# A change to a kernel

A Trainium2 kernel in raw Bass. Each change is traced through the code before it is run; then its result is given, and at the end why.

## The inputs

From the reference program:

~~~python
D_MODEL = 1024
BATCH = 1
SEQ = 256
DEPTH = 2
CHUNK = 64
HEAD_DIM = 64
D_POOL = D_MODEL // 4
POOL_WINDOWS = (2, 4, 8, 16)
N_POOL_GROUPS = len(POOL_WINDOWS)
POOL_GROUP = D_POOL // N_POOL_GROUPS
D_CHUNK = 3 * D_MODEL // 8
N_CHUNK_HEADS = D_CHUNK // HEAD_DIM
LEFT_CHUNKS = 8
BAND = (LEFT_CHUNKS + 1) * CHUNK
REL_CLIP = 128
D_SB = D_MODEL - D_POOL - D_CHUNK
N_SB_HEADS = D_SB // HEAD_DIM
SB_BLOCK = 128
D_IN = D_POOL + 3 * D_CHUNK + 3 * D_SB
D_FF = ((8 * D_MODEL // 3 + 127) // 128) * 128
N_EXPERTS = 8
TOP_K = 2
D_FF_EXPERT = D_FF
N_DENSE = (DEPTH + 1) // 2
N_MOE = DEPTH // 2
ALPHA = (2.0 * DEPTH) ** 0.25
BETA = (8.0 * DEPTH) ** -0.25
LN_EPS = 1e-5
RMS_EPS = 1e-6
NEG_INF = -1e30
GRID_W = 64
BLOCK = 128
NA_HEADS = 8
NA_ROW_K = 8
NA_COL_K = 16
SW_Q_HEADS = 8
SW_KV_HEADS = 2
SW_WINDOW = 128
DIFF_HEADS = 4
N_BRANCH = 3
BRANCH_W = 512
D_FF_2 = 2816
ROPE_THETA = 10000.0
EPS = 1e-6
NEG = -1e30
A_W = NA_HEADS * HEAD_DIM
B_QW = SW_Q_HEADS * HEAD_DIM
def setup_inputs(seed=0):
    out = dict(first_inputs(seed))
    for name, value in second_inputs(seed + 1).items():
        if name != "x":
            out[name + "_2"] = value
    return out
def setup_inputs(seed=0):
    import zlib
    import numpy as np
    out = dict(_drawn_inputs(seed))
    spreads = {}
    factors = {'pool_scale': 3.155, 'sw_sink_2': 8.0, 'diff_lambda_k1_2': 4.998, 'ffn2_post_g_2': 2.706}
    for name, (base, spread) in spreads.items():
        noise = np.random.default_rng([zlib.crc32(name.encode()), seed]).standard_normal(out[name].shape)
        drawn = base * np.exp(spread * noise) if base else spread * noise
        out[name] = __import__('jax').numpy.asarray(drawn.astype(out[name].dtype))
    for name, factor in factors.items():
        out[name] = (out[name] * factor).astype(out[name].dtype)
    return out
~~~

## The kernel

This version passes the check below. Parts that the changes do not touch are left out, as marked.

~~~python
import math
from contextlib import ExitStack
import numpy as np
import concourse.bass as bass
from concourse import mybir
F32 = mybir.dt.float32
F32R = mybir.dt.float32r
I32 = mybir.dt.int32
BF16 = mybir.dt.bfloat16
ALU = mybir.AluOpType
ACT = mybir.ActivationFunctionType
AX_X = mybir.AxisListType.X
P = 128
D = 1024
# ... lines 15 to 17 left out
HD = 64
N_LAYERS = 2
FF = 2816
FCH = 256
N_FCH = FF // FCH
# ... lines 23 to 89 left out
class Chunk:
    def __init__(self, half, rest):
        self.half, self.rest = half, rest
    def at(self, base):
        return self.half * 2 + (self.rest + base)
    def turns(self, first):
        return self.half + (self.rest // 2 + first)
    def next(self, n=1):
        return Chunk(self.half, self.rest + n)
class Expert:
    def __init__(self, index, odd):
        self.index, self.odd = index, odd
# ... lines 102 to 104 left out
def program(nc, a, out):
    with ExitStack() as ctx:
        def sb(name, shape, dt=F32):
            return ctx.enter_context(nc.sbuf_tensor(name, shape, dt))
        def sem(name):
            return ctx.enter_context(nc.semaphore(name))
        with nc.sbuf_tensor("x_hi", [P, TT, D], F32R) as x_hi, \
                nc.sbuf_tensor("kept", [P, 2 * FCH], F32) as _, \
                nc.sbuf_tensor("x_lo", [P, TT, D], F32R) as x_lo, \
                nc.sbuf_tensor("y_hi", [P, D], F32R) as y_hi, \
                nc.sbuf_tensor("y_lo", [P, D], F32R) as y_lo:
            pass
# ... lines 117 to 121 left out
        with nc.sbuf_tensor("mixb", [P, TT, 3072], F32) as mixb:
            pass
        with nc.sbuf_tensor("lo_b", [P, 2, 2048], F32R) as lo_b:
            pass
        raw_b = sb("raw_b", [P, 2, 2048])
        hi_b = sb("hi_b", [P, 2048], F32R)
        x = sb("x", [P, TT, D])
        uT_hi = sb("uT_hi", [P, KD, S], F32R)
        uT_lo = sb("uT_lo", [P, KD, S], F32R)
        hT_hi = sb("hT_hi", [P, 4, S], F32R)
        hT_lo = sb("hT_lo", [P, 4, S], F32R)
# ... lines 133 to 138 stand in the diff
        mask = sb("mask", [P, TT, S])
        ident = sb("ident", [P, P])
        rope = sb("rope", [P, 2, TT, HD])
        pre_g = sb("pre_g", [P, 3 * N_LAYERS * KD])
# ... lines 143 to 181 left out
        hi_c = x_hi[:, :, :].rearrange("p t d -> p (t d)")
# ... lines 183 to 185 left out
        def places(which):
            return tp[:, which // 2, 8 * which:8 * which + 8]
# ... lines 188 to 192 left out
        pp = ctx.enter_context(nc.psum_tensor("pp", [P, TT, 512], F32))
        tp = ctx.enter_context(nc.psum_tensor("tp", [P, 2, 512], F32))
# ... lines 195 to 201 left out
        s_earlylo = sem("s_earlylo")
        s_al = [sem("s_al0"), sem("s_al1")]
        s_bl = [sem("s_bl0"), sem("s_bl1")]
        s_ahi = sem("s_ahi")
# ... lines 206 to 211 stand in the diff
        s_pp = sem("s_pp")
        s_ppa = sem("s_ppa")
        s_ppv = sem("s_ppv")
        s_acc = [sem("s_acc0"), sem("s_acc1")]
# ... lines 216 to 309 left out
        def ffn_walk(eng, experts, a_side, b_side, head, tail):
            head()
            if experts == 1:
# ... lines 313 to 315 left out
                with eng.Fori(0, (N_FCH - 5) // 2) as i:
                    for r in range(2):
                        both(a_side, b_side, Chunk(i, 2 + r), e, i * 2 + (r + 3), e, i * 2 + (r + 2))
                for j in range(N_FCH - 3, N_FCH - 1):
                    both(a_side, b_side, Chunk(0, j), e, j + 1, e, j)
                tail(Chunk(0, N_FCH - 1), e, N_FCH - 1)
                return
            def expert(e, half, rest, following):
                for r in range(4):
                    both(a_side, b_side, Chunk(half, rest + r), e, r + 1, e, r)
                pairs = (N_FCH - 5) // 2 if following else (N_FCH - 5) // 2 - 1
                with eng.Fori(0, pairs) as i:
                    for r in range(2):
                        both(a_side, b_side, Chunk(i + half, rest + 4 + r), e, i * 2 + (r + 5), e, i * 2 + (r + 4))
                if not following:
                    for j in range(N_FCH - 3, N_FCH - 1):
                        both(a_side, b_side, Chunk(half, rest + j), e, j + 1, e, j)
                if following:
                    both(a_side, b_side, Chunk(half, rest + N_FCH - 1), following, 0, e, N_FCH - 1)
            expert(Expert(0, 0), 0, 0, Expert(1, 1))
            with eng.Fori(0, experts // 2 - 1) as ep:
                odd, even = Expert(ep * 2 + 1, 1), Expert(ep * 2 + 2, 0)
                expert(odd, ep * N_FCH, N_FCH, even)
                expert(even, ep * N_FCH, 2 * N_FCH, Expert(ep * 2 + 3, 1))
            final_half = (experts // 2 - 1) * N_FCH
            expert(Expert(experts - 1, 1), final_half, N_FCH, None)
            tail(Chunk(final_half, 2 * N_FCH - 1), Expert(experts - 1, 1), N_FCH - 1)
# ... lines 343 to 348 left out
        def units_in(kind, it):
            before, between, behind, items = UNITS[kind]
            return before + between + behind if it is None else sum(items[it])
        def halves_in(kind, it):
            before, between, behind, items = HALVES[kind]
            return before + between + behind if it is None else sum(items[it])
# ... lines 355 to 358 left out
        def is_last_rows(e, j):
            return is_last(e) and isinstance(j, int) and j == N_FCH - 1
        def both(a_side, b_side, c, ea, ja, eb, jb):
            a_side(c.next(), ea, ja)
            b_side(c, eb, jb)
        @block.sync
        def _(sp):
            n = Tally()
            sp.dma_start(ident[:, :], a["c_ident"]).then_inc(s_xin[0], 16)
            sp.dma_start(x[:, 0, :], a["x"][0, 0:P, :]).then_inc(s_xin[0], 16)
            sp.dma_start(raw_a[:, 0, 0:2048], a["w_in"][0][:, 0:2048]).then_inc(s_early, 16)
            sp.dma_start(x[:, 1, :], a["x"][0, P:2 * P, :]).then_inc(s_xin[1], 16)
            sp.dma_start(raw_a[:, 0, 2048:4096], a["w_in"][0][:, 2048:4096]).then_inc(s_al[0], 16)
            n["a"] = 1
            n["b"], n["bu"] = 1, 2
            def weight(src):
                slot, w = n["a"] % 2, src.shape[1]
                if n["a"] >= 2:
                    sp.wait_ge(s_alo, n["a"] - 1)
                for j in range(2):
                    cs = slice(j * w // 2, (j + 1) * w // 2)
                    sp.dma_start(raw_a[:, slot, cs], src[:, cs]).then_inc(s_al[slot], 16)
                n["a"] += 1
            def gate_up(weights, slot, e, j):
                for g in range(2):
                    sp.dma_start(raw_a[:, slot, g * 2048:(g + 1) * 2048],
                                 weights[0][bass.ds(e * P, P), bass.ds(j * 4096 + g * 2048, 2048)]) \
                      .then_inc(s_al[slot], 16)
            def first(weights, j):
                sp.wait_ge(s_alo, n["a"] - 1)
                gate_up(weights, n["a"] % 2, 0, j)
                n["a"] += 1
            def ffn(weights, experts, earlier, ahead=None):
                a0, b0, bu0 = n["a"] - 2, n["b"] - 1, n["bu"]
                if earlier:
                    sp.wait_ge(s_acc[1], earlier)
# ... lines 395 to 400 stand in the diff
                    sp.dma_start(raw_b[:, slot, :], weights[1][bass.ds(e * P, P), bass.ds(j * 2048, 2048)]) \
                      .then_inc(s_bl[slot], 16)
                def expert(e, half, odd, last):
                    with sp.Fori(0, (N_FCH - 3) // 2) as i:
                        for r in range(2):
                            side_a(Chunk(i + half, odd + r), e, i * 2 + (r + 2))
                            side_b(Chunk(i + half, odd + r), e, i * 2 + r)
                    side_a(Chunk(half + 4, odd), e, N_FCH - 1)
                    side_b(Chunk(half + 4, odd), e, N_FCH - 3)
# ... lines 410 to 418 stand in the diff
                        c = Chunk(half + 4, odd + 1 + r)
                        if not last:
                            side_a(c, e + 1, r)
                        elif ahead:
                            ahead(r)
                        side_b(c, e, N_FCH - 2 + r)
                if experts == 1:
                    expert(0, 0, 0, True)
                else:
                    with sp.Fori(0, experts // 2 - 1) as ep:
                        expert(ep * 2, ep * N_FCH, 0, False)
                        expert(ep * 2 + 1, ep * N_FCH + 5, 1, False)
                    expert(experts - 2, (experts // 2 - 1) * N_FCH, 0, False)
                    expert(experts - 1, (experts // 2 - 1) * N_FCH + 5, 1, True)
                n["b"] += experts * N_FCH
                n["bu"] += experts * N_FCH - 1
# ... lines 435 to 449 left out
            for l in range(N_LAYERS):
# ... lines 451 to 458 left out
                sp.wait_ge(s_mixed, 2 * (l + 1))
                ffn(ffn2[l], 1, 5 + 3 * l, (lambda j: first(ffn1[l + 1], j)) if l + 1 < N_LAYERS else None)
            for tt in range(TT):
                sp.wait_ge(s_x, TT * 3 * N_LAYERS + tt + 1)
                sp.dma_start(out[0, tt * P:(tt + 1) * P, :], x[:, tt, :]).then_inc(s_out, 16)
            sp.wait_ge(s_out, 32)
        @block.tensor
        def _(pe):
# ... lines 467 to 473 left out
            def group(srcs, value, bank=None):
                if bank is None:
                    bank = n["g"] % 2
                    n["g"] += 1
                if bank_free[bank] is not None:
                    pe.wait_ge(*bank_free[bank])
                for dst, src in srcs:
                    mm = nc.tensor.transpose(tp[:, bank, dst:dst + P], src, ident[:, :])
# ... lines 482 to 493 left out
            def transpose_rows(src, beside=None, both_now=False, at=4, idle=0):
# ... lines 495 to 604 left out
            def ffn(experts, sparse=False, ahead=False):
                a0, b0, g0, lo0, ppv0 = n["a"], n["b"], n["g"], n["lo"], n["ppv"]
                tiles = 1 if sparse else TT
                def gate_up(c, e, j):
                    slot = (a0 + c.rest) % 2
                    pe.wait_ge(s_alo, c.at(a0 + 1))
# ... lines 611 to 631 left out
                def turn(c):
                    bank = (g0 + c.rest) % 2
                    pe.wait_ge(s_ppv, c.half * 4 + (2 * c.rest + 2 + ppv0))
                    pe.wait_ge(s_tlo, c.at(lo0 - 1))
                    for kk in range(2):
                        for tt in range(tiles):
                            at = (kk * tiles + tt) * P
# ... lines 639 to 641 left out
                def enter(c):
                    pe.wait_ge(s_blo, c.at(b0 + 1))
                    pe.wait_ge(s_tlo, c.at(lo0 + 1))
                def part(c, kk, tt, e, j, halves=(0, 1)):
# ... lines 646 to 649 left out
                    hb = hi_c if slot and not sparse or is_last_rows(e, j) and sparse else hi_b
# ... lines 651 to 667 left out
                def side_b(c, e, j):
                    if not sparse and isinstance(j, int) and j == 0 and is_first(e):
                        pe.wait_ge(s_accfree, n["acc"])
                    if experts == 1 and isinstance(j, int) and j == N_FCH - 2:
                        enter(c)
                        part(c, 0, 0, e, j)
                        turn(c.next())
                        part(c, 0, 1, e, j)
                        part(c, 1, 0, e, j)
                        return
                    if sparse and is_last(e) and isinstance(j, int) and j == N_FCH - 2:
                        enter(c)
                        part(c, 0, 0, e, j)
                        turn(c.next())
                        part(c, 1, 0, e, j).then_inc(s_bused, 1)
                        return
                    down(c, e, j).then_inc(s_bused, 1)
                    turn(c.next())
                    if not sparse or not isinstance(j, int):
                        return
                    if j == 1 and not is_first(e):
                        pe.wait_ge(s_ylo, e.index)
                        scatter(0, 2 * (1 - e.odd), 1 - e.odd).then_inc(s_scat, 1)
                    if j == 2 and not is_first(e):
                        pe.wait_ge(s_merged, e.index * 2)
                        scatter(1, 2 * (1 - e.odd), 1 - e.odd).then_inc(s_scat, 1)
                    if j == 3 and not is_last(e):
                        pe.wait_ge(s_merged, e.index * 2 + 1)
                        gather(Expert(None, 1 - e.odd), e.index + 2)
                def tail(c, e, j):
                    if sparse:
# ... lines 699 to 704 left out
                        for h in range(2):
                            pe.wait_ge(s_ylo, experts + h)
                            if h == 0:
                                pe.wait_ge(s_merged, 2 * experts - 1)
# ... lines 709 to 712 left out
                    for tt in range(TT):
                        if experts == 1 and tt == 1:
                            part(Chunk(c.half, c.rest - 1), 1, 1, e, j - 1).then_inc(s_bused, 1)
# ... lines 716 to 734 left out
            def attend(kind, src, between, behind, item):
# ... lines 736 to 751 left out
                def qk(m):
# ... lines 753 to 759 left out
                    turned = qkT[base:base + HD, (tq0 + m // 2) % 2, :]
# ... lines 761 to 828 left out
            def mixer():
                n["unit"] = 0
                fill_free[:] = pp_free
                turned, evicted = {}, {}
                def units(count):
                    for _ in range(count):
# ... lines 835 to 841 left out
                        if what == "out":
                            bank, ks, cs = half, range(4), slice(512 * half, 512 * half + 512)
                            pe.wait_ge(s_tlo, turned[tt])
# ... lines 845 to 884 left out
                def sw_item(it, part):
                    if it < TT and part == 0:
                        pe.wait_ge(s_o, turned["na"])
                        turn(rows, OUT_AT["na"], it)
                    units(UNITS["sw"][3][it][part])
                def diff_item(it, part):
                    if it < TT and part == 0:
                        pe.wait_ge(s_o, turned["sw"])
# ... lines 893 to 925 left out
            def first_mixer(i):
                n["worked"] = n["out"] = 0
                fill_free[:] = pp_free
                turned = {}
                def halves(count):
                    for _ in range(count):
                        tt, part = n["worked"] // 2 % 2, n["worked"] % 2
                        if n["worked"] % 4 == 0 and (i or n["worked"]):
                            slot[0] = take_a()
                        elif i == 0 and n["worked"] == 0:
                            pe.wait_ge(s_earlylo, 1)
                            slot[0] = 0
                        elif i == 0 and n["worked"] == 1:
                            take_a()
                        n["worked"] += 1
                        if part == 0 and fill_free[tt] is not None:
                            pe.wait_ge(*fill_free[tt])
                        wait_tile(tt)
                        wh = hi_a[:, slot[0], :].rearrange("p (k n) -> p k n", k=KD)
                        wl = lo_a[:, slot[0], :].rearrange("p (k n) -> p k n", k=KD)
                        ts = slice(tt * P, (tt + 1) * P)
                        mm = products(pp[:, tt, :], range(4 * part, 4 * part + 4), ts, lambda k: wh[:, k, :],
                                      lambda k: wl[:, k, :])
                        if part:
                            mm.then_inc(s_fill, 1)
                            n[("fea", "fev")[tt]] += 1
                            fill_free[tt] = ((s_fea, n["fea"]), (s_fev, n["fev"]))[tt]
                def out_piece():
                    tt, h = n["out"] // 2, n["out"] % 2
                    if n["out"] == 0:
                        slot[0] = take_a()
                    n["out"] += 1
                    pe.wait_ge(*fill_free[h])
                    pe.wait_ge(s_tlo, turned[tt, 0])
                    wh = hi_a[:, slot[0], :].rearrange("p (k n) -> p k n", k=4)
                    wl = lo_a[:, slot[0], :].rearrange("p (k n) -> p k n", k=4)
                    ts, cs = slice(tt * P, (tt + 1) * P), slice(512 * h, 512 * h + 512)
                    for k in range(4):
                        mm = split3(pp[:, h, :], uT_hi[:, k, ts], uT_lo[:, k, ts], wh[:, k, cs], wl[:, k, cs],
                                    k == 0, k == 3)
                    mm.then_inc(s_fill, 1)
                    n["fev"] += 1
                    fill_free[h] = (s_fev, n["fev"])
                def out_rest():
# ... lines 970 to 972 left out
                    for tt in range(TT):
                        pe.wait_ge(s_tlo, turned[tt, 4])
# ... lines 975 to 1026 left out
                def sb_item(it, part):
# ... lines 1028 to 1119 left out
            pe.sem_inc(s_bused, 2)
# ... lines 1121 to 1139 left out
        def _(act):
# ... lines 1141 to 1143 left out
            landed_b = [0, 0]
            def hi_chunk_a(freed=None):
# ... lines 1146 to 1150 left out
                nc.scalar.activation(hi_a[:, slot, :], raw_a[:, slot, :], ACT.Copy).then_inc(s_ahi, 1)
                n["a"] += 1
            def hi_tile(tt, gained=False):
                for g in range(2):
# ... lines 1155 to 1159 left out
                    else:
                        act.wait_ge(s_tps, n["g"])
                        src = tp[:, (n["g"] - 1) % 2, :]
                    nc.scalar.activation(uT_hi[:, 4 * g:4 * g + 4, tt * P:(tt + 1) * P],
                                         src.rearrange("p (k s) -> p k s", k=4), ACT.Copy).then_inc(s_thi, 1)
            def hi_turned(tt):
                n["g"] += 1
                act.wait_ge(s_tps, n["g"])
                nc.scalar.activation(hT_hi[:, :, tt * P:(tt + 1) * P], tp[:, 0, :].rearrange("p (k s) -> p k s", k=4),
                                     ACT.Copy).then_inc(s_thi, 1)
            def hi_halves(size=4096):
# ... lines 1171 to 1173 left out
                for part in range(2):
                    cs = slice(part * size // 2, (part + 1) * size // 2)
                    nc.scalar.activation(hi_a[:, slot, cs], raw_a[:, slot, cs], ACT.Copy) \
# ... lines 1177 to 1186 left out
            def gathered(odd, count):
                act.wait_ge(s_gath, count)
                nc.scalar.activation(put(odd), pp[:, 1, 0:S], ACT.Copy)
                nc.scalar.activation(uT_hi[:, :, odd * P:(odd + 1) * P].rearrange("p (b k) s -> p b k s", b=2),
                                     acc[:, 2 * odd:2 * odd + 2, :].rearrange("p b (k s) -> p b k s", s=P), ACT.Copy) \
                  .then_inc(s_ghi, 1)
            def gathered_opening():
                for h in range(2):
                    act.wait_ge((s_gathfront, s_gath)[h], 1)
                    nc.scalar.activation(uT_hi[:, 4 * h:4 * h + 4, 0:P],
                                         acc[:, h, :].rearrange("p (k s) -> p k s", s=P), ACT.Copy) \
                      .then_inc((s_ghifront, s_ghi)[h], 1)
                nc.scalar.activation(put(0), pp[:, 1, 0:S], ACT.Copy)
            def split_y(odd):
                nc.scalar.activation(y_hi[:, :].rearrange("p (h c) -> p h c", h=2), acc[:, 2 * odd:2 * odd + 2, :],
                                     ACT.Copy).then_inc(s_yhi, 1)
            def split_y_half(odd, h):
                nc.scalar.activation(y_hi[:, 512 * h:512 * h + 512], acc[:, 2 * odd + h, :], ACT.Copy) \
                  .then_inc(s_yhi, 1)
            def ffn(experts, final=False, sparse=False, scaled=False):
                a1, b0, g0, pp0, bu0 = n["a"], n["b"], n["g"], n["pp"], n["bu"]
                tiles = 1 if sparse else TT
                last = experts * N_FCH - 1
                base, base_b = list(landed), list(landed_b)
                def hi_next(c, part):
                    if final and isinstance(c.half, int) and c.at(0) >= last - 1:
                        return
                    slot = (a1 + c.rest) % 2
                    if part == 0:
                        act.wait_ge(s_al[slot], c.turns(0) * 32 + (base[slot] + 32))
                    cs = slice(part * 2048, (part + 1) * 2048)
                    nc.scalar.activation(hi_a[:, slot, cs], raw_a[:, slot, cs], ACT.Copy) \
                      .then_inc((s_ahalf, s_ahi)[part], 1)
# ... lines 1220 to 1224 left out
                          .then_inc(s_ppa, TT // tiles)
                def hi_hidden(c):
                    slot = (b0 - 1 + c.rest) % 2
                    act.wait_ge(s_tps, c.at(g0 + 1))
# ... lines 1229 to 1246 stand in the diff
                    if scaled:
                        n["pre"] += 1
                        act.wait_ge(s_pre, n["pre"])
                    body(Chunk(0, 0), Expert(0, 0), None)
                def body(c, e, j):
# ... lines 1252 to 1264 stand in the diff
                        last_rows(c)
                        silu(c, (1,))
                        hi_hidden(c)
                        hi_next(c, 0)
# ... lines 1269 to 1275 stand in the diff
                        split_y(1 - e.odd)
                    if sparse and isinstance(j, int) and j == 4 and not is_last(e):
                        gathered(1 - e.odd, e.index + 2)
                def tail(c, e, j):
                    if sparse:
# ... lines 1281 to 1293 stand in the diff
                n["g"] += k
                n["pp"] += 2 * k
            def squares(srcs, unused=None):
                for src, col, b, scale in srcs:
# ... lines 1298 to 1300 left out
                    if unused is None:
# ... lines 1302 to 1333 left out
            def attend(kind, between, behind, item, turned=None):
# ... lines 1335 to 1338 left out
                def pair():
                    n["g"] += 1
                    act.wait_ge(s_tps, n["g"])
                    nc.scalar.activation(qkT[:, n["qkT"] % 2, :], tp[:, 0, :], ACT.Copy).then_inc(s_qkT, 1)
# ... lines 1343 to 1348 left out
                def copy_pT(it):
# ... lines 1350 to 1353 left out
                    nc.scalar.activation(pT[:, I % 2, :, :].rearrange("p k s -> p (k s)"), acc[:, 2 + I % 2, :],
                                         ACT.Copy).then_inc(s_pte, 1)
# ... lines 1356 to 1362 left out
                for it in range(items):
                    if kind != "sb":
                        copy_pT(it)
                    if turned and it < TT:
                        turned(it)
# ... lines 1368 to 1386 left out
            def mixer(l):
# ... lines 1388 to 1391 left out
                def units(count):
                    for _ in range(count):
# ... lines 1394 to 1398 left out
                        if what == "in" and u == 1:
                            dst, c0 = projected(which)
# ... lines 1401 to 1414 left out
                def mix(kind, behind, gates=None, turned=None):
# ... lines 1416 to 1426 left out
                    attend(kind, lambda: units(UNITS[kind][1]), behind, item, turned)
# ... lines 1428 to 1444 left out
            def first_mixer(i):
                n["worked"] = 0
                def halves(count):
                    for _ in range(count):
                        m, tt, part = n["worked"] // 4, n["worked"] // 2 % 2, n["worked"] % 2
                        n["worked"] += 1
                        if part:
                            n["fill"] += 1
                            act.wait_ge(s_fill, n["fill"])
                            if tt == 0:
                                nc.scalar.activation(rows[:, 0, 512 * m:512 * (m + 1)], pp[:, 0, :], ACT.Copy) \
                                  .then_inc(s_fea, 1)
                def turned(tt, k0, src):
                    n["g"] += 1
                    act.wait_ge(s_tps, n["g"])
                    nc.scalar.activation(uT_hi[:, k0:k0 + 4, tt * P:(tt + 1) * P],
                                         src.rearrange("p (k s) -> p k s", k=4), ACT.Copy).then_inc(s_thi, 1)
# ... lines 1462 to 1464 left out
                def work(kind, it, part):
                    todo = HALVES[kind][3][it][part]
                    if part == 0 and it in FIRST_SPLIT[kind]:
                        halves(FIRST_SPLIT[kind][it])
                        todo -= FIRST_SPLIT[kind][it]
                        hi_halves()
                    halves(todo)
                def chunk_item(it, part):
                    work("chunk", it, part)
                    if it == 5 and part == 0:
                        act.wait_ge(s_pla, i + 1)
                        nc.scalar.activation(sums, pp[0:64, :, :], ACT.Copy).then_inc(s_plb, 1)
                def sb_item(it, part):
                    work("sb", it, part)
                    if it == 4 and part == 0:
                        hi_halves()
# ... lines 1481 to 1487 stand in the diff
                        turned(0, 0, tp[:, 0, :])
                        turned(1, 0, pp[:, 0, :])
                halves(4)
                hi_halves()
                halves(HALVES["chunk"][0] - 4)
                attend("chunk", lambda: halves(HALVES["chunk"][1]), lambda: halves(HALVES["chunk"][2]), chunk_item)
                attend("sb", lambda: halves(HALVES["sb"][1]), lambda: halves(HALVES["sb"][2]), sb_item)
                act.wait_ge(s_o, n["item"])
                branch(2, 640, 1024)
                for tt in range(TT):
                    turned(tt, 4, tp[:, tt, :])
# ... lines 1499 to 1519 left out
            nc.scalar.activation(hi_a[:, 0, 0:2048], raw_a[:, 0, 0:2048], ACT.Copy).then_inc(s_ahalf, 1)
# ... lines 1521 to 1523 left out
            nc.scalar.activation(hi_a[:, 0, 2048:4096], raw_a[:, 0, 2048:4096], ACT.Copy).then_inc(s_ahi, 1)
            hi_tile(1)
            for i in range(N_LAYERS):
                if i == 0:
                    hi_halves()
                    act.wait_ge(s_rt, 16)
                    nc.scalar.activation(rt_parts[:, :, 0, :], rt[:, :].rearrange("p (k e) -> p k e", k=KD), ACT.Copy) \
# ... lines 1531 to 1534 left out
                for tt in range(TT):
                    norm_squares(tt)
                    if i == 1 and tt == 1:
                        nc.scalar.activation(x_hi[:, 0, :], x[:, 0, :], ACT.Copy).then_inc(s_xhi, 1)
                    hi_tile(tt)
                n["acc"] -= 1
                if i == 1:
                    nc.scalar.activation(x_hi[:, 1, :], x[:, 1, :], ACT.Copy).then_inc(s_xhi, 1)
                out_chunk(True)
                n["acc"] += 1
                if i == 1:
# ... lines 1546 to 1551 left out
                    start, landed_start, landed_b_start = Tally(n), list(landed), list(landed_b)
# ... lines 1553 to 1558 left out
                    landed_b[:] = landed_b_start
                    with act.If(full > 0):
                        act.wait_ge(s_glo, 1)
                        for g in range(4):
                            act.wait_ge(s_back, g + 1)
                            nc.scalar.activation(uT_hi[:, g % 2 * 4:g % 2 * 4 + 4, g // 2 * P:(g // 2 + 1) * P],
                                                 tp[:, g % 2, :].rearrange("p (k s) -> p k s", k=4), ACT.Copy) \
# ... lines 1566 to 1604 left out
        def _(dve):
# ... lines 1606 to 1618 left out
            def gained_tile(which):
                for g in range(2):
# ... lines 1621 to 1623 left out
                    nc.vector.tensor_tensor(pT[:, g, :, :].rearrange("p k s -> p (k s)").rearrange("p (k s) -> p k s", k=4),
                                            tp[:, (n["g"] - 1) % 2, :].rearrange("p (k s) -> p k s", k=4),
                                            pre_g[:, cs].unsqueeze(2).to_broadcast([P, 4, P]), ALU.mult) \
                      .then_inc(s_gained, 1)
            def lo_tile(tt, gained=False):
                for g in range(2):
# ... lines 1630 to 1634 left out
                    src = pT[:, g, :, :].rearrange("p k s -> p (k s)") if gained else tp[:, (n["g"] - 1) % 2, :]
                    nc.vector.tensor_tensor(uT_lo[:, ks, ts], src.rearrange("p (k s) -> p k s", k=4),
                                            uT_hi[:, ks, ts].bitcast(F32), ALU.subtract).then_inc(s_tlo, 1)
            def lo_turned(tt):
# ... lines 1639 to 1642 left out
                nc.vector.tensor_tensor(hT_lo[:, :, ts], tp[:, 0, :].rearrange("p (k s) -> p k s", k=4),
# ... lines 1644 to 1666 left out
            def write_pick(e, count):
                for tt in range(TT):
                    ins = nc.vector.tensor_scalar(pick(e.odd)[:, tt * P:(tt + 1) * P], slot_ids,
                                                  slot_of[:, tt, bass.ds(count, 1)], None, ALU.is_equal)
# ... lines 1671 to 1695 left out
            def merge(tt, bank, e):
                dve.wait_ge(s_merged, e * 2 + 1)
                o = merged[:, tt, :].rearrange("p (h c) -> p h c", h=2)
                nc.vector.scalar_tensor_tensor(out=o, in0=acc[:, bank:bank + 2, :],
                                               scalar=gates[:, tt, bass.ds(e, 1)], in1=o, op0=ALU.mult,
# ... lines 1701 to 1706 stand in the diff
                    for c, part in left:
                        lo_next(c, part)
                def lo_next(c, part):
                    if final and isinstance(c.half, int) and c.at(0) >= N_FCH - 2:
                        return
                    slot = (a1 + c.rest) % 2
                    dve.wait_ge((s_ahalf, s_ahi)[part], c.at((half0, a1)[part] + 1))
# ... lines 1714 to 1718 left out
                def hidden(c, e, which=range(tiles)):
                    for tt in which:
# ... lines 1721 to 1725 left out
                        elif experts == 1 or sparse:
                            ins = nc.vector.tensor_tensor(o, s, u, ALU.mult)
                        else:
                            ins = nc.vector.scalar_tensor_tensor(out=o, in0=s,
                                                                 scalar=gates[:, tt, bass.ds(e.index, 1)],
                                                                 in1=u, op0=ALU.mult, op1=ALU.mult)
                        ins.then_inc(s_ppv, TT // tiles)
                def turned(c):
                    slot = (b0 + c.rest) % 2
                    dve.wait_ge(s_thi, c.at(hi0 + 1))
                    ks = slice(slot, slot + 1) if sparse else slice(2 * slot, 2 * slot + 2)
                    nc.vector.tensor_tensor(hT_lo[:, ks, :].rearrange("p k s -> p (k s)"),
# ... lines 1738 to 1748 stand in the diff
                        wait_pre()
                    body(Chunk(0, 0), Expert(0, 0), None)
                def merge_before(tt, e):
                    dve.wait_ge(s_scat, e.index * 2 + (tt - 1))
# ... lines 1753 to 1759 stand in the diff
                        return
                    if experts == 1 and isinstance(j, int) and j == N_FCH - 1:
                        hidden(c, e, (0,))
                        lo_b_rows(c)
                        hidden(c, e, (1,))
                        turned(c)
                        lo_next(c, 0)
                        left.append((c, 1))
                        return
                    else:
# ... lines 1770 to 1776 stand in the diff
                        lo_next(c, 1)
                    if sparse and isinstance(j, int):
                        if j == 0:
                            split_y(1 - e.odd, e.index)
# ... lines 1781 to 1784 left out
                        if j == 4 and is_last(e):
                            dve.wait_ge(s_merged, 2 * experts - 1)
# ... lines 1787 to 1789 left out
                def tail(c, e, j):
                    if sparse:
                        for h in range(2):
                            split_y_half(e.odd, experts + h, h)
                        dve.wait_ge(s_merged, 2 * experts)
                        left.extend([(c, 0), (c, 1)])
                ffn_walk(dve, experts, body, lambda c, e, j: None, head, tail)
                k = experts * N_FCH
# ... lines 1798 to 1803 stand in the diff
                n["ppa"] += 2 * k
                return rest
            def norm_sum(tt, sparse=False, factor=ALPHA):
                bank = 2 - 2 * tt if sparse else 2 * tt
# ... lines 1808 to 1833 left out
            def layer_norm(sparse=False, which=None, factor=ALPHA, routed=False):
                n["acc"] += 1
                n["ss"] += 2 if which is None else 4
                gained = which is not None
# ... lines 1838 to 1866 left out
            def post_back(tt, turned=True):
                wait_rstd()
                for h in range(2):
# ... lines 1870 to 1873 left out
                    if turned:
# ... lines 1875 to 1889 left out
            def attend(kind, dst, ahead, item, done=None, opening=None, early=None):
# ... lines 1891 to 2013 left out
            def first_mixer(i):
                n["worked"] = n["out"] = 0
                gains = []
                def halves(count):
                    for _ in range(count):
                        m, tt, part = n["worked"] // 4, n["worked"] // 2 % 2, n["worked"] % 2
                        n["worked"] += 1
                        if part:
                            n["fill"] += 1
                            if tt == 0:
                                n["fea"] += 1
                            else:
                                dve.wait_ge(s_fill, n["fill"])
                                n["fev"] += 1
                                nc.vector.tensor_copy(rows[:, 1, 512 * m:512 * (m + 1)], pp[:, 1, :]) \
                                  .then_inc(s_fev, 1)
                def turned(tt, k0, src):
                    n["thi"] += 1
                    n["g"] += 1
                    dve.wait_ge(s_thi, n["thi"])
                    ks, ts = slice(k0, k0 + 4), slice(tt * P, (tt + 1) * P)
                    nc.vector.tensor_tensor(uT_lo[:, ks, ts], src.rearrange("p (k s) -> p k s", k=4),
                                            uT_hi[:, ks, ts].bitcast(F32), ALU.subtract).then_inc(s_tlo, 1)
# ... lines 2037 to 2040 left out
                def out_piece():
                    tt, h = n["out"] // 2, n["out"] % 2
                    n["out"] += 1
                    n["fill"] += 1
                    n["fev"] += 1
                    dve.wait_ge(s_fill, n["fill"])
                    cs = slice(512 * h, 512 * h + 512)
                    nc.vector.scalar_tensor_tensor(out=x[:, tt, cs], in0=x[:, tt, cs], scalar=ALPHA, in1=pp[:, h, :],
                                                   op0=ALU.mult, op1=ALU.add).then_inc(s_fev, 1)
                def last_out(part):
                    slot = n["a"] % 2
                    if part == 0:
                        n["half"] += 1
                        dve.wait_ge(s_ahalf, n["half"])
                    else:
                        n["a"] += 1
                        dve.wait_ge(s_ahi, n["a"])
                    cs = slice(2048 * part, 2048 * part + 2048)
                    ins = nc.vector.tensor_tensor(lo_a[:, slot, cs], raw_a[:, slot, cs], hi_a[:, slot, cs].bitcast(F32),
                                                  ALU.subtract)
                    if part:
                        ins.then_inc(s_alo, 1)
                def work(kind, it):
                    todo = halves_in(kind, it)
                    if it in FIRST_SPLIT[kind]:
                        halves(FIRST_SPLIT[kind][it])
                        todo -= FIRST_SPLIT[kind][it]
                        lo_halves()
                    halves(todo)
                def chunk_item(it):
                    work("chunk", it)
                def sb_item(it):
                    work("sb", it)
                    if it == 0:
                        slot = gain()
                        dve.wait_ge(s_plc, i + 1)
                        link(nc.vector.tensor_tensor(t[:, :, 0:D_POOL], pp[:, 0, :].rearrange("p (t d) -> p t d", t=TT),
                                                     vec[:, slot, 0:D_POOL].unsqueeze(1).to_broadcast([P, TT, D_POOL]),
# ... lines 2079 to 2103 stand in the diff
                    branch(tt, 2, 640, 1024)
                    signal(s_rows)
                signal(s_vecused)
                out_piece()
                for tt in range(TT):
                    turned(tt, 4, tp[:, tt, :])
                out_piece()
# ... lines 2111 to 2134 left out
            def mixer(l, lam_init):
# ... lines 2136 to 2152 left out
                def units(count):
                    for _ in range(count):
# ... lines 2155 to 2161 left out
                        if what == "in":
# ... lines 2163 to 2165 left out
                            dst, c0 = projected(which)
                            dve.wait_ge(s_fill, n["fill"])
                            n["fev"] += 1
                            nc.vector.tensor_scalar(dst[:, 1, c0:c0 + width], pp[:, 1, 0:width],
# ... lines 2170 to 2412 left out
        def _(g):
# ... lines 2414 to 2427 left out
            def root(count, c0, c1, eps, signalled):
# ... lines 2429 to 2431 left out
                dst = pre_rstd if signalled is s_pre else rstd[:, c0:c1]
                link(nc.gpsimd.tensor_scalar(ss[:, c0:c1], ss[:, c0:c1], eps, None, ALU.add))
                nc.gpsimd.tensor_tensor(dst, ss[:, c0:c1], half_pow[:, c0:c1], ALU.pow).then_inc(signalled, 1)
# ... lines 2435 to 2502 left out
            for i in range(N_LAYERS):
# ... lines 2504 to 2516 left out
                if i == 1:
                    g.wait_ge(s_maskused, n["maskused"])
                    for k, dst in enumerate((slot_ids, before_op, any_op)):
                        g.dma_start(dst, a["c_slots"][:, k * P:(k + 1) * P]).then_inc(s_slots, 16)
# ... lines 2521 to 2524 left out
            for l in range(N_LAYERS):
# ... lines 2526 to 2530 left out
                for h in range(NA_HEADS):
# ... lines 2532 to 2535 left out
                    for r in range(NA_ROWS):
                        src = bass.AP(ext2.tensor, ((l * NA_HEADS + h) * 7 + r) * 127,
                                      [[1, GRID_W], [127, NA_ROWS], [1, GRID_W]])
                        dst = bias[64 * (r % 2):64 * (r % 2) + 64, slot, r // 2, :]
                        g.dma_start(dst.rearrange("p (a b) -> p a b", a=NA_ROWS), src).then_inc(s_nbld[slot], 16)
# ... lines 2541 to 2623 left out
~~~

## The check

Each version is built for the chip and then run in the instruction-level simulator with its race detector on. The run must end, and the outputs must be finite and agree with the reference within bounds. A version can fail by a data race, a semaphore race, a deadlock, NaN or inf, wrong values, a read of memory that it has not written, or a refusal by the build. The simulator fills memory that was never written with NaN and refuses most reads of bytes that still belong to an earlier tile.

## Change 1, to the kernel above

~~~diff
--- before.py
+++ after.py
@@ -133,6 +133,8 @@
         merged = sb("merged", [P, TT, D])
         vec = sb("vec", [P, 2, D])
         qkT = sb("qkT", [P, 2, 512])
+        with nc.sbuf_tensor("raw_c", [P, 2048], F32) as raw_c:
+            pass
         sc = sb("sc", [P, 2, TT, S])
         pT = sb("pT", [P, 2, TT, S])
         bias = sb("bias", [P, 2, TT, S])
@@ -206,6 +208,7 @@
         s_ahalf = sem("s_ahalf")
         s_alo = sem("s_alo")
         s_accfront = [sem("s_accfront0"), sem("s_accfront1")]
+        s_blast = sem("s_blast")
         s_bhi = sem("s_bhi")
         s_blo = sem("s_blo")
         s_bused = sem("s_bused")
@@ -395,6 +398,9 @@
                 def side_a(c, e, j):
                     sp.wait_ge(s_alo, c.at(a0 + 1))
                     gate_up(weights, (a0 + c.rest) % 2, e, j)
+                def last_rows():
+                    sp.dma_start(raw_c[:, :], weights[1][bass.ds((experts - 1) * P, P), bass.ds((N_FCH - 1) * 2048, 2048)]) \
+                      .then_inc(s_blast, 16)
                 def side_b(c, e, j):
                     slot = (b0 + c.rest) % 2
                     sp.wait_ge(s_bused, c.at(bu0 - 1))
@@ -410,9 +416,9 @@
                     if last:
                         n["a"] = a0 + experts * N_FCH
                     if last and experts > 1:
+                        side_b(Chunk(half + 4, odd + 1), e, N_FCH - 2)
+                        last_rows()
                         ahead(0)
-                        for r in range(2):
-                            side_b(Chunk(half + 4, odd + 1 + r), e, N_FCH - 2 + r)
                         ahead(1)
                         return
                     for r in range(2):
@@ -1229,18 +1235,22 @@
                     ks = slice(slot, slot + 1) if sparse else slice(2 * slot, 2 * slot + 2)
                     nc.scalar.activation(hT_hi[:, ks, :].rearrange("p k s -> p (k s)"),
                                          tp[:, (g0 + c.rest) % 2, 0:tiles * S], ACT.Copy).then_inc(s_thi, 1)
-                def hi_rows(c, dst):
+                def hi_rows(c, dst, src=None):
                     slot = (b0 - 1 + c.rest) % 2
-                    act.wait_ge(s_bl[slot], c.turns(0) * 16 + (base_b[slot] + 16))
-                    nc.scalar.activation(dst[:, :], raw_b[:, slot, :], ACT.Copy).then_inc(s_bhi, 1)
+                    if src is None:
+                        act.wait_ge(s_bl[slot], c.turns(0) * 16 + (base_b[slot] + 16))
+                    else:
+                        act.wait_ge(s_blast, 16)
+                    nc.scalar.activation(dst[:, :], raw_b[:, slot, :] if src is None else src, ACT.Copy) \
+                      .then_inc(s_bhi, 1)
                 def last_rows(c):
                     act.wait_ge(s_bused, c.at(bu0 - 1))
                     hi_rows(c, hi_c if (b0 - 1 + c.rest) % 2 else hi_b)
-                def down_side(c):
+                def down_side(c, src=None):
                     slot = (b0 - 1 + c.rest) % 2
                     hi_hidden(c)
                     act.wait_ge(s_bused, c.at(bu0 if sparse else bu0 - 1))
-                    hi_rows(c, hi_c if slot and not sparse else hi_b)
+                    hi_rows(c, hi_c if slot and not sparse else hi_b, src)
                 def head():
                     if sparse:
                         nc.scalar.activation(stat[:, 146:147], zcol, ACT.Silu)
@@ -1252,13 +1262,14 @@
                     if sparse and is_last_rows(e, j):
                         silu(c)
                         hi_hidden(c)
-                        hi_next(Chunk(c.half, c.rest - 1), 1)
+                        hi_next(c, 0)
                         return
                     if sparse and is_last(e) and isinstance(j, int) and j == N_FCH - 2:
                         silu(c)
                         hi_next(c, 0)
                         down_side(c)
-                        hi_rows(c.next(), hi_c)
+                        hi_rows(c.next(), hi_c, raw_c[:, :])
+                        hi_next(c, 1)
                         return
                     if experts == 1 and isinstance(j, int) and j == N_FCH - 1:
                         silu(c, (0,))
@@ -1269,7 +1280,7 @@
                     else:
                         silu(c)
                         hi_next(c, 0)
-                        down_side(c)
+                        down_side(c, raw_c[:, :] if is_last_rows(e, j) else None)
                     hi_next(c, 1)
                     if sparse and isinstance(j, int) and j == 0:
                         act.wait_ge(s_bused, c.at(bu0))
@@ -1281,13 +1292,13 @@
                         for h in range(2):
                             act.wait_ge(s_ylast, h + 1)
                             split_y_half(e.odd, h)
-                        for part in range(2):
-                            hi_next(c, part)
+                        hi_next(c, 1)
                 ffn_walk(act, experts, body, lambda c, e, j: None, head, tail)
                 k = experts * N_FCH
                 for c in range(k):
                     landed[(a1 + c) % 2] += 32
-                    landed_b[(b0 - 1 + c) % 2] += 16
+                    if experts == 1 or c + 1 < k:
+                        landed_b[(b0 - 1 + c) % 2] += 16
                 n["bu"] += k - 1
                 n["a"] += k
                 n["b"] += k
@@ -1481,7 +1492,7 @@
                     if it == 0 and part == 0:
                         act.wait_ge(s_o, n["i0"])
                         branch(1, 256, 640)
-                    if it == 1 and part == 0:
+                    if it == 1 and part == 1:
                         act.wait_ge(s_plo, i + 1)
                         branch(0, 0, 256)
                     if it == 3 and part == 0:
@@ -1701,6 +1712,7 @@
                                                op1=ALU.add).then_inc(s_merged, 1)
             def ffn(experts, final=False, sparse=False, scaled=False):
                 a1, b0, g0, hi0, ppa0, half0 = n["a"], n["b"], n["g"], n["thi"], n["ppa"], n["half"]
+                bu0 = n["bu"] + 2
                 tiles = 1 if sparse else TT
                 left = []
                 def rest():
@@ -1738,11 +1750,15 @@
                                             tp[:, (g0 + c.rest) % 2, 0:tiles * S],
                                             hT_hi[:, ks, :].rearrange("p k s -> p (k s)").bitcast(F32),
                                             ALU.subtract).then_inc(s_tlo, 1)
-                def lo_b_rows(c, spare=False):
+                def lo_b_rows(c, spare=False, own=False):
                     dve.wait_ge(s_bhi, c.at(b0 + 1))
                     slot = (b0 + c.rest) % 2
                     hb = hi_c if slot and not sparse or spare else hi_b
-                    nc.vector.tensor_tensor(lo_b[:, slot, :], raw_b[:, slot, :], hb[:, :].bitcast(F32),
+                    src = raw_b[:, slot, :]
+                    if own:
+                        dve.wait_ge(s_bused, c.at(bu0 - 1))
+                        src = raw_c[:, :]
+                    nc.vector.tensor_tensor(lo_b[:, slot, :], src, hb[:, :].bitcast(F32),
                                             ALU.subtract).then_inc(s_blo, 1)
                 def head():
                     if scaled:
@@ -1753,7 +1769,7 @@
                     merge(tt, 2 * (1 - e.odd), e.index - 1)
                 def body(c, e, j):
                     if sparse and is_last_rows(e, j):
-                        lo_b_rows(c, True)
+                        lo_b_rows(c, True, True)
                         hidden(c, e)
                         turned(c)
                         lo_next(Chunk(c.half, c.rest - 1), 1)
@@ -1770,7 +1786,7 @@
                         hidden(c, e)
                         lo_next(c, 0)
                         turned(c)
-                        lo_b_rows(c)
+                        lo_b_rows(c, own=is_last_rows(e, j))
                     if sparse and isinstance(j, int) and j in (2, 3) and not is_first(e):
                         merge_before(j - 2, e)
                     if not (sparse and is_last(e) and isinstance(j, int) and j == N_FCH - 2):
@@ -1798,6 +1814,7 @@
                 n["a"] += k
                 n["half"] += k
                 n["b"] += k
+                n["bu"] += k - 1
                 n["g"] += k
                 n["thi"] += k
                 n["pp"] += 2 * k
@@ -2079,25 +2096,27 @@
                                                      ALU.mult))
                         signal(s_vecused)
                         signal(s_plo)
-                    if it == 2:
+                    if it == 3:
+                        turned(0, 0, tp[:, 0, :])
+                        turned(1, 0, pp[:, 0, :])
+                    if it in (4, 5):
+                        out_piece()
+                def sb_done(it):
+                    if it == 1:
                         wait_rstd()
                         gains.append(gain())
                         for tt in range(TT):
                             branch(tt, 0, 0, 256)
                             branch(tt, 1, 256, 640)
                             signal(s_rows)
-                    if it == 3:
-                        turned(0, 0, tp[:, 0, :])
-                        turned(1, 0, pp[:, 0, :])
-                    if it in (4, 5):
-                        out_piece()
+                    if it == 4:
+                        last_out(0)
                 halves(4)
                 lo_halves()
                 n["g"] += 3
                 attend("chunk", t[:, :, 256:640], lambda: halves(halves_in("chunk", None) - 4), chunk_item)
                 n["g"] += 3
-                attend("sb", t[:, :, 640:1024], lambda: halves(halves_in("sb", None)), sb_item,
-                       lambda it: last_out(0) if it == 4 else None)
+                attend("sb", t[:, :, 640:1024], lambda: halves(halves_in("sb", None)), sb_item, sb_done)
                 last_out(1)
                 wait_rstd()
                 for tt in range(TT):
~~~

### Trace

1. Hunks in order.
   - `raw_c` [P, 2048] F32 is opened and closed before `sc`, so it shares bytes with what is allocated next.
   - `s_blast` is a new semaphore.
   - SP gains `last_rows()`: one DMA of the last expert's chunk 10 into `raw_c`, +16 on `s_blast`.
   - SP's end for `experts > 1` becomes `side_b` of chunk 9, `last_rows`, `ahead(0)`, `ahead(1)`.
   - ACT `hi_rows`/`down_side` take a `src`. The sparse end moves `hi_next` calls earlier, and `landed_b` omits the last chunk.
   - ACT `first_mixer` moves `branch(0, 0, 256)` from part 0 to part 1 of item 1.
   - DVE gets `n["bu"]` and `bu0`, and `lo_b_rows(own=...)` with a wait on `s_bused`.
   - DVE `first_mixer` moves two branch scalings from `sb_item(2)` to `sb_done(1)`. `last_out(0)` stays at the done of item 4.

2. Space. `raw_c` takes 2048*4 = 8192 bytes per partition. `sc` is 2*2*256*4 = 4096 and `pT` the same, so `raw_c` covers exactly `sc` and `pT`. The peak does not grow. The operands are F32 SBUF on ACT, DVE and DMA, and [P, 2048] matches `dst[:, :]` and `lo_b[:, slot, :]`.

3. Does the DMA into `raw_c` meet a live user of `sc` or `pT`? `copy_pT` writes `pT` in the attentions ahead of the sparse walk; `gained_tile` writes it and `lo_tile` reads it only in the layer norm after the walk. SP issues `last_rows` after `side_b` of chunk 86 (33*2+20), which waits `s_bused` at `c.at(bu0 - 1)` = bu0+85, the end of chunk 84 on PE. PE reaches that only through DVE's and ACT's earlier work, so the uses ahead of the walk are ordered before the DMA. The homes of `pick`, `put` and the silu output are in omitted lines; no printed line of the expert walk touches `sc` or `pT`.

4. Which chunk does `hi_next(c)` convert? A first reading gives c+1. That fails: DVE's last body runs `hidden(c, e)` before `lo_next(Chunk(c.half, c.rest - 1), 1)`, so `hidden(87)` would wait for its own weights. The final guard `c.at(0) >= last - 1` settles it: c=86 and 87 have no successor in the walk, so c converts chunk c+2. SP agrees, since `side_a(Chunk(0,0))` loads j=2.

5. Can SP's new order deadlock? `hi_next(86, 0)` waits for `ahead(0)`. That call now sits behind `side_b(86)`, which needs chunk 84 done. PE's order is gate_up(85), down(84), gate_up(86), down(85), so down(84) is issued before the matmuls that `silu(86)` awaits. Where `ahead` is the `first` form, it waits `s_alo` at n["a"]-1 = a0+87, which is chunk 86's low part, made by `lo_next(84)` in body 84. `ahead(1)` waits a0+88, made in body 85. Neither needs ACT past body 86. Closed for that form; the body of the MoE `ahead` is omitted.

6. ACT's sparse end. At j=9: silu(86), `hi_next(86,0)`, `down_side(86)`, `hi_rows(87, hi_c, raw_c)`, `hi_next(86,1)`. At j=10: silu(87), `hi_hidden(87)`, `hi_next(87,0)`. Tail: `hi_next(87,1)`. The increments stay ahalf, ahi, ahalf, ahi. Each overwrite of `hi_a` follows the silu that waited for that slot's gate and up products. Part 1 carries no `s_al` wait, but its part 0 waited for the whole +32.

7. `hi_rows(87, ...)` lost the wait on `s_bl`, which had carried chunk 85's completion. `down_side(86)` just before waits `c.at(bu0)` = bu0+86 when sparse, the end of chunk 85. In the dense arm `down_side(87)` waits bu0+86 itself. `s_blast` reaches 16 once, so `act.wait_ge(s_blast, 16)` means all data landed; the Trainium skill's DMA page says only the full 16 does. One MoE walk exists (N_MOE = 1), and either branch of the If waits once.

8. `lo_b` occupies the bytes of `raw_b`, since it is opened and closed just before. Writing `lo_b[slot]` for chunk 87 therefore overwrites chunk 85's low rows. The old protection was the DMA chain; the new one is `dve.wait_ge(s_bused, c.at(bu0 - 1))`. Is the count right? PE starts with `sem_inc(s_bused, 2)`, and SP starts n["bu"] at 2. DVE uses n["bu"]+2 and adds k-1 per ffn. A dense single ffn increments for chunks 0 to 8 and once in the tail for chunk 9: 10 = k-1. For c=87 the wait is bu0+86, exactly chunk 85 done, and PE issues down(85) without needing DVE's body 87. The same count serves the dense arm. Its restoration between If arms lies in omitted lines.

9. `landed_b`. The last chunk no longer raises `s_bl[slot]`, and `if experts == 1 or c + 1 < k` skips the same 16. n["b"] still advances by 88 on each engine, so slot parity holds. The single-expert case has its own branch in `body` for j = N_FCH-1, so `raw_c` is not read there, and `experts == 1` keeps its 16.

10. Readers of `raw_c` against later writers of `sc`/`pT`. DVE's read follows ACT's through `s_bhi`. The next attention comes after the layer norm that consumes the tail's sums, which need `s_blo` from that DVE read. Ordered.

11. The `first_mixer` move. DVE's `sb_done(1)` waits for rstd, which needs ACT's `branch(0)` at item 1 part 1, which needs `s_plo`, signalled by DVE in `sb_item(0)`. Any halves of ACT's in that part would need PE fills; DVE would free its own bank of them, `pp[:, 1]`, in `work("sb", 1)`, before the done call. No cycle in the printed lines; the placement of part 1 and of the done callback inside `attend` is omitted.

12. Counters after that move. The gain order (item 0, then the branches) is unchanged, and so are the two `s_rows` signals. `turned(0, 0, ...)` stays at item 3, after the branches. Columns 0 to 640 belong to the pool and chunk outputs, finished before `sb_done(1)`: the pool product is scaled in `sb_item(0)` and chunk attention has ended.

13. Weighing. No certain fault appears. The riskiest new access is DVE's write of `lo_b` from `raw_c` over chunk 85's rows, closed by `dve.wait_ge(s_bused, c.at(bu0 - 1))`. The residual doubts are the aliasing of `sc`/`pT` with unseen MoE scratch (a data race) and the unseen order in `attend` (a deadlock). The forecast is a pass.

Verdict before the run: it passes the check (chance of passing: 70 in 100).

### Result

The version passed the check. It also gave the right result on a Trainium2 chip.

## Why change 1 passed

A near version failed with a semaphore race:

~~~text
SemaphoreRace: Activation (I-14386) waits for semaphore $108 s_bl0 >= 784, which can be met by SP (I-648) (incremented it to 784) and also by SP (I-651) (incremented it to 800): on hardware the wait may pass after either.
~~~

From that version to this one:

~~~diff
--- before.py
+++ after.py
@@ -209,4 +209,5 @@
         s_alo = sem("s_alo")
         s_accfront = [sem("s_accfront0"), sem("s_accfront1")]
+        s_blast = sem("s_blast")
         s_bhi = sem("s_bhi")
         s_blo = sem("s_blo")
@@ -398,7 +399,7 @@
                     sp.wait_ge(s_alo, c.at(a0 + 1))
                     gate_up(weights, (a0 + c.rest) % 2, e, j)
-                def last_rows(c):
+                def last_rows():
                     sp.dma_start(raw_c[:, :], weights[1][bass.ds((experts - 1) * P, P), bass.ds((N_FCH - 1) * 2048, 2048)]) \
-                      .then_inc(s_bl[(b0 + c.rest) % 2], 16)
+                      .then_inc(s_blast, 16)
                 def side_b(c, e, j):
                     slot = (b0 + c.rest) % 2
@@ -417,5 +418,5 @@
                     if last and experts > 1:
                         side_b(Chunk(half + 4, odd + 1), e, N_FCH - 2)
-                        last_rows(Chunk(half + 4, odd + 2))
+                        last_rows()
                         ahead(0)
                         ahead(1)
@@ -1237,5 +1238,8 @@
                 def hi_rows(c, dst, src=None):
                     slot = (b0 - 1 + c.rest) % 2
-                    act.wait_ge(s_bl[slot], c.turns(0) * 16 + (base_b[slot] + 16))
+                    if src is None:
+                        act.wait_ge(s_bl[slot], c.turns(0) * 16 + (base_b[slot] + 16))
+                    else:
+                        act.wait_ge(s_blast, 16)
                     nc.scalar.activation(dst[:, :], raw_b[:, slot, :] if src is None else src, ACT.Copy) \
                       .then_inc(s_bhi, 1)
@@ -1294,5 +1298,6 @@
                 for c in range(k):
                     landed[(a1 + c) % 2] += 32
-                    landed_b[(b0 - 1 + c) % 2] += 16
+                    if experts == 1 or c + 1 < k:
+                        landed_b[(b0 - 1 + c) % 2] += 16
                 n["bu"] += k - 1
                 n["a"] += k
~~~

The easiest place to break is the early load of the last rows. SP issues `last_rows()` straight after `side_b` of chunk 86, which waits only for chunk 84 to be used. ACT's `down_side` of chunk 85 waits for that same count when sparse (one less in the dense arm), then waits on `s_bl[slot]` for chunk 85's rows. So the DMAs of chunks 85 and 87, of equal parity, can both be in flight at that wait.

The line that keeps it right is `.then_inc(s_blast, 16)`, read by `act.wait_ge(s_blast, 16)`. `if experts == 1 or c + 1 < k` then keeps ACT's `s_bl` count equal to what SP raises.

The near version put the last load on `s_bl[(b0 + c.rest) % 2]`. Its message says ACT's wait for `s_bl0 >= 784` can be met by I-648 (784) or I-651 (800). These are likely the DMAs of chunks 85 and 87; I-648, a wait, chunk 86's DMA and I-651 fit the ids.

The rule, from the Trainium skill's DMA page and the message: two in-flight DMAs must not share a semaphore whose wait aims at the first when the second's increment is ordered neither after that wait nor after the first's increment. In the kernel before the change, `side_b` for chunk 87 waited for chunk 85's use, which follows ACT's wait, so its increment came later.

The trace in hindsight. The forecast was right. Step 7 decided most of it: `s_blast` rises once to 16 and the full count means all data landed; step 9 kept `landed_b` in agreement. Recounted: chunk 86 waits bu0+85, chunk 87's low-rows write waits bu0+86, and k-1 is 10 for a dense ffn.

The trace missed why a separate semaphore is needed at all. Step 13 gave the riskiest place as the `lo_b` write, not two loads in flight on one `s_bl`.

Steps 3, 5, 8, 10 and 11 rested partly on left-out lines: the MoE scratch, the MoE `ahead`, the count across the If arms, the order before the next attention, and `attend`. The pass in the simulator settles these there on the path that it ran, and the right result on the chip agrees.

To carry over. When a DMA is issued earlier because its buffer is now its own, check whether the wait it skipped also kept its semaphore increment behind an earlier load's wait. If so, and if nothing else orders that increment after the earlier load's wait or after its increment, check that it has its own semaphore and that the old one's expected count drops to match.
